# A change to a kernel

A Trainium2 kernel in raw Bass. Each change is traced through the code before it is run; then its result is given, and at the end why.

## The inputs

From the reference program:

~~~python
D_MODEL = 1024
BATCH = 1
SEQ = 2048
DEPTH = 1
DEC_BATCH = 8
DEC_SEQ = 16
PAST_LEN = 512
CHUNK = 64
QBLOCK = 128
N_HEADS = 8
QK_NOPE = 64
QK_ROPE = 32
V_DIM = 64
Q_LORA = 256
KV_LORA = 256
ROPE_THETA = 10000.0
MLA_WIDTH = N_HEADS * V_DIM
ATTN_SCALE = 1.0 / math.sqrt(QK_NOPE + QK_ROPE)
POOL_WINDOWS = (2, 4, 8, 16)
N_POOL_GROUPS = 4
POOL_WIDTH = D_MODEL - MLA_WIDTH
POOL_GROUP_W = POOL_WIDTH // N_POOL_GROUPS
POOL_HIST = max(POOL_WINDOWS) - 1
IN_WIDTH = Q_LORA + KV_LORA + QK_ROPE + POOL_WIDTH
D_FF = 2816
CONV_W = 3
PLE_DIM = 256
ALPHA = (2 * DEPTH) ** 0.25
BETA = (8 * DEPTH) ** -0.25
LN_EPS = 1e-5
RMS_EPS = 1e-6
NEG = -1e30
kernel_name = "mla_pool_convffn_deepnorm_stream_step"
_drawn_inputs = setup_inputs
def setup_inputs(seed: int = 0) -> dict:
    key = jax.random.key(seed)
    ks = jax.random.split(key, 32)
    f32 = jnp.float32
    nrm = lambda k, shape, std: jax.random.normal(k, shape, f32) * std
    return {
        "x_prompt": nrm(ks[0], (BATCH, SEQ, D_MODEL), 1.0),
        "x_sample": nrm(ks[1], (DEC_BATCH, DEC_SEQ, D_MODEL), 1.0),
        "cache_ckv": nrm(ks[2], (DEPTH, DEC_BATCH, PAST_LEN, KV_LORA), 1.0),
        "cache_krope": nrm(ks[3], (DEPTH, DEC_BATCH, PAST_LEN, QK_ROPE), 1.0),
        "state_pool": nrm(ks[4], (DEPTH, DEC_BATCH, POOL_HIST, POOL_WIDTH), 1.0),
        "state_ffn_conv": nrm(ks[5], (DEPTH, DEC_BATCH, CONV_W - 1, 2 * D_FF), 1.0),
        "p_prompt": nrm(ks[6], (DEPTH, BATCH, SEQ, PLE_DIM), 1.0),
        "p_sample": nrm(ks[7], (DEPTH, DEC_BATCH, DEC_SEQ, PLE_DIM), 1.0),
        "w_in": nrm(ks[8], (DEPTH, D_MODEL, IN_WIDTH), D_MODEL ** -0.5),
        "g_q": 1.0 + nrm(ks[9], (DEPTH, Q_LORA), 0.02),
        "w_q_b": nrm(ks[10], (DEPTH, Q_LORA, N_HEADS * (QK_NOPE + QK_ROPE)), Q_LORA ** -0.5),
        "g_kv": 1.0 + nrm(ks[11], (DEPTH, KV_LORA), 0.02),
        "w_kv_b": nrm(ks[12], (DEPTH, KV_LORA, N_HEADS * (QK_NOPE + V_DIM)), KV_LORA ** -0.5),
        "w_pool": nrm(ks[13], (DEPTH, N_POOL_GROUPS, POOL_GROUP_W, POOL_GROUP_W), POOL_GROUP_W ** -0.5),
        "s_pool": 1.0 + nrm(ks[14], (DEPTH, POOL_WIDTH), 0.02),
        "w_o": nrm(ks[15], (DEPTH, D_MODEL, D_MODEL), BETA * D_MODEL ** -0.5),
        "ln1_g": 1.0 + nrm(ks[16], (DEPTH, D_MODEL), 0.02),
        "ln1_b": nrm(ks[17], (DEPTH, D_MODEL), 0.02),
        "w_up": nrm(ks[18], (DEPTH, D_MODEL, 2 * D_FF), D_MODEL ** -0.5),
        "w_dw": nrm(ks[19], (DEPTH, CONV_W, 2 * D_FF), CONV_W ** -0.5),
        "b_dw": nrm(ks[20], (DEPTH, 2 * D_FF), 0.02),
        "w_down": nrm(ks[21], (DEPTH, D_FF, D_MODEL), BETA * D_FF ** -0.5),
        "w_pg": nrm(ks[22], (DEPTH, D_MODEL, D_MODEL), D_MODEL ** -0.5),
        "w_pe": nrm(ks[23], (DEPTH, PLE_DIM, D_MODEL), BETA * PLE_DIM ** -0.5),
        "ln2_g": 1.0 + nrm(ks[24], (DEPTH, D_MODEL), 0.02),
        "ln2_b": nrm(ks[25], (DEPTH, D_MODEL), 0.02),
    }
def setup_inputs(seed=0):
    import zlib
    import numpy as np
    out = dict(_drawn_inputs(seed))
    spreads = {}
    factors = {'cache_krope': 4.322,
     'g_q': 8.0,
     'g_kv': 2.817,
     's_pool': 8.0,
     'ln1_g': 2.822,
     'ln1_b': 2.811,
     'b_dw': 7.138,
     'ln2_g': 2.847,
     'ln2_b': 2.806}
    for name, (base, spread) in spreads.items():
        noise = np.random.default_rng([zlib.crc32(name.encode()), seed]).standard_normal(out[name].shape)
        drawn = base * np.exp(spread * noise) if base else spread * noise
        out[name] = __import__('jax').numpy.asarray(drawn.astype(out[name].dtype))
    for name, factor in factors.items():
        out[name] = (out[name] * factor).astype(out[name].dtype)
    return out
~~~

## The kernel

This version passes the check below. Parts that the changes do not touch are left out, as marked.

~~~python
from contextlib import ExitStack
import concourse.bass as bass
from concourse import mybir
F32 = mybir.dt.float32
F32R = mybir.dt.float32r
ACT = mybir.ActivationFunctionType
ALU = mybir.AluOpType
AX = mybir.AxisListType
P = 128
D = 1024
KD = D // P
SEQ = 2048
ROWS, NEW, PAST = 8, 16, 512
SAMPLE = ROWS * NEW
TOK = SEQ + SAMPLE
LORA = 256
ROPE = 32
NOPE = 64
VD = 64
HEADS = 8
MLA = HEADS * VD
# ... lines 22 to 26 left out
CW = 512
CHUNKS = SEQ // CW
ALPHA = 2.0 ** 0.25
SCALE = (NOPE + ROPE) ** -0.5
NEG = -1e30
ds = bass.ds
class Arena:
    def __init__(self, nc, ctx, tag):
        self.nc, self.ctx, self.tag = nc, ctx, tag
    def sb(self, name, shape, dt=F32):
        return self.ctx.enter_context(self.nc.sbuf_tensor(f"{self.tag}_{name}", shape, dt))
    def bank(self, name):
        return self.ctx.enter_context(self.nc.psum_tensor(f"{self.tag}_{name}", [P, 512], F32))
    def sem(self, name):
        return self.nc.alloc_semaphore(name=f"{self.tag}_{name}")
def take(eng, met):
    eng.sem_inc(met, 1)
def f32(ap):
    return ap.bitcast(F32)
# ... lines 46 to 59 left out
def phase_project(nc, g):
    with ExitStack() as ctx:
        ar = Arena(nc, ctx, "pj")
        sb, bank, sem = ar.sb, ar.bank, ar.sem
# ... lines 64 to 81 left out
        kr_t = sb("kr_t", [ROPE, 3, CW])
# ... lines 83 to 92 left out
        const_in, met = sem("const_in"), sem("met")
        trig_in = sem("trig_in")
        hist_in = sem("hist_in")
        cleared = sem("cleared")
# ... lines 97 to 119 left out
        SAMPLE_C = CHUNKS
# ... lines 121 to 150 left out
        def _(sp):
            sp.dma_start(gains[:, :], g["gains"]).then_inc(const_in, 16)
            sp.dma_start(inv_cnt[:, :, :, :], g["inv_cnt"]).then_inc(const_in, 16)
            for m in range(W_PIECES):
                if m >= 2 * RAW and m % 2:
                    sp.wait_ge(split_odd, (m - 2 * RAW) // 2 + 1)
                elif m >= 2 * RAW:
# ... lines 158 to 176 left out
            def store(c, width):
# ... lines 178 to 184 left out
                sp.dma_start(g["kr_t"][:, ds(c * CW, width)], kr_t[:, 2, 0:width]).then_inc(st_kr, 16)
            load_x(0, first=True)
            load_trig(0)
            with sp.Fori(0, CHUNKS - 1) as c:
# ... lines 189 to 193 left out
            last = CHUNKS - 1
# ... lines 195 to 213 left out
        def _(pool):
# ... lines 215 to 237 left out
            with pool.Fori(0, CHUNKS // 2) as it:
# ... lines 239 to 242 left out
        def _(act):
# ... lines 244 to 293 left out
            act.wait_ge(const_in, 32)
            for m in range(W_PIECES):
                hi, _ = w_dst[m]
# ... lines 297 to 302 left out
            with act.Fori(0, CHUNKS // 2) as it:
# ... lines 304 to 307 left out
        def _(dve):
            dve.memset(u[:, :, :], 0.0).then_inc(cleared, 1)
            dve.memset(f32(ones[:, :]), 1.0).then_inc(cleared, 1)
# ... lines 311 to 313 left out
            dve.wait_ge(cleared, 2)
# ... lines 315 to 319 left out
            dve.wait_ge(const_in, 32)
# ... lines 321 to 368 left out
            def chunk(c, width, sample=False):
# ... lines 370 to 383 left out
                dve.tensor_tensor(kr_t[:, 0, 0:width], src[0:32, 0:width], trig[0:32, 0:width], ALU.mult)\
                   .then_inc(kr_mul, 1)
                dve.tensor_tensor(kr_t[:, 1, 0:width], src[32:64, 0:width], trig[32:64, 0:width], ALU.mult)\
# ... lines 387 to 389 left out
                dve.tensor_tensor(kr_t[:, 2, 0:width], kr_t[:, 0, 0:width], kr_t[:, 1, 0:width], ALU.add)\
# ... lines 391 to 393 left out
            with dve.Fori(0, CHUNKS) as c:
# ... lines 395 to 398 left out
        def _(pe):
            pe.sem_inc(unit_done, NU)
            pe.sem_inc(tmp_used, 8)
            pe.wait_ge(cleared, 2)
# ... lines 403 to 415 left out
            def chunk(c, par, width):
                for n in range(NU):
# ... lines 418 to 427 left out
                    elif n < 4:
# ... lines 429 to 442 left out
            with pe.Fori(0, CHUNKS // 2) as it:
# ... lines 444 to 447 left out
def phase_heads(nc, g):
    with ExitStack() as ctx:
        ar = Arena(nc, ctx, "hd")
        sb, bank, sem = ar.sb, ar.bank, ar.sem
# ... lines 452 to 461 left out
        trig_in, met = sem("trig_in"), sem("met")
# ... lines 463 to 480 left out
        def _(sp):
            for i in range(4):
                sp.sem_inc(stored[i], 16 * 4)
            def load(c, width, pieces, first=False):
                for k in range(pieces):
                    if not first:
                        sp.wait_ge(split_lo, HD_W + 4 * c - 4 + k + 1)
                    elif k % 2:
                        sp.wait_ge(split_odd, k // 2 + 1)
                    else:
                        sp.wait_ge(split_lo, k + 1)
                    src = (g["qn_t"], g["c_t"])[k // 2]
                    sp.dma_start(raw[:, k, 0:width], src[(k % 2) * P:(k % 2 + 1) * P, ds(c * CW, width)])\
                      .then_inc(landed[k], 16)
            def load_trig(c):
                sp.dma_start(trig[64:128, :], g["trig_k"][:, ds(c * CW, CW)]).then_inc(trig_in, 16)
            def store(c, width, n):
# ... lines 498 to 501 left out
                if n < 8:
                    dst, src = g["q_t"][n * 96:(n + 1) * 96, ds(c * CW, width)], out[0:96, n % 4, 0:width]
                elif n < 12:
                    dst, src = g["k_t"][(n - 8) * P:(n - 7) * P, ds(c * CW, width)], out[:, n % 4, 0:width]
# ... lines 506 to 510 left out
            load(0, CW, 4, first=True)
            load_trig(0)
            with sp.Fori(0, CHUNKS - 1) as c:
                load(c + 1, CW, 4)
# ... lines 515 to 518 left out
            load(CHUNKS, SAMPLE, 2)
            for n in range(16):
                store(CHUNKS - 1, CW, n)
                if n == 7:
                    load_trig(CHUNKS)
            for n in range(8):
                store(CHUNKS, SAMPLE, n)
            for i in range(4):
                sp.wait_ge(stored[i], (nth(CHUNKS - 1, 4, 3) + 2) * 16)
        @block.gpsimd
        def _(pool):
# ... lines 530 to 533 left out
            def split(c, par, width, pieces):
                for k in range(pieces):
                    pool.wait_ge(split_hi, HD_W + 4 * c + k + 1)
                    pool.tensor_tensor(x_lo[:, par, k, 0:width], raw[:, k, 0:width], f32(x_hi[:, par, k, 0:width]),
                                       ALU.subtract).then_inc(split_lo, 1)
            split(0, 0, CW, 4)
            with pool.Fori(0, CHUNKS // 2 - 1) as it:
                split(2 * it + 1, 1, CW, 4)
                split(2 * it + 2, 0, CW, 4)
            split(CHUNKS - 1, 1, CW, 4)
            split(CHUNKS, 0, SAMPLE, 2)
        @block.scalar
        def _(act):
# ... lines 547 to 550 left out
            def split(c, par, width, pieces):
                for k in range(pieces):
                    act.wait_ge(landed[k], 16 * (c + 2))
                    if k == 0:
                        act.wait_ge(done, nth(c - 2, 16, 15))
                    act.activation(x_hi[:, par, k, 0:width], raw[:, k, 0:width], ACT.Copy).then_inc(split_hi, 1)
            def copy(c, n, width):
                act.wait_ge(done, nth(c, 16, n))
                act.wait_ge(stored[n % 4], nth(c, 4, n // 4 - 1) * 16)
                rows, by = (NOPE, SCALE) if n < 8 else (P, 1.0)
                act.activation(out[0:rows, n % 4, 0:width], ps[n % 8][0:rows, 0:width], ACT.Copy, scale=by)\
                   .then_inc(copied, 1)
            def chunk(c, par, width, following):
                if following is not None:
                    split(c + 1, 1 - par, *following)
# ... lines 566 to 570 left out
            with act.Fori(0, CHUNKS // 2 - 1) as it:
                chunk(2 * it, 0, CW, (CW, 4))
                chunk(2 * it + 1, 1, CW, (CW, 4))
            chunk(CHUNKS - 2, 0, CW, (CW, 4))
            chunk(CHUNKS - 1, 1, CW, (SAMPLE, 2))
            chunk(CHUNKS, 0, SAMPLE, None)
        @block.vector
        def _(dve):
# ... lines 579 to 597 left out
            with dve.Fori(0, CHUNKS) as c:
                chunk(c, CW)
            chunk(CHUNKS, SAMPLE)
        @block.tensor
        def _(pe):
            pe.sem_inc(done, 16)
            pe.wait_ge(split_odd, HD_W // 2)
            def chunk(c, par, width):
                def x(k, a=0, b=width):
                    return x_hi[:, par, k, a:b], x_lo[:, par, k, a:b]
                for n in range(16 if width == CW else 8):
# ... lines 609 to 617 left out
                    for k in range(2):
                        if n < 8:
                            w, m = (wq_hi[:, n, k, :], wq_lo[:, n, k, :]), x(k)
                        elif n < 12:
# ... lines 622 to 628 left out
            with pe.Fori(0, CHUNKS // 2) as it:
                chunk(2 * it, 0, CW)
                chunk(2 * it + 1, 1, CW)
            chunk(CHUNKS, 0, SAMPLE)
QT = SEQ // P
STRIPS = HEADS * CHUNKS
UNITS_A = [(h, c, kt) for h in range(HEADS) for c in range(CHUNKS) for kt in range(4 * c + 4)]
PEAKS = [(h, t, c) for h in range(HEADS) for t in range(QT) for c in range(t // 4 + 1)]
NUA = len(UNITS_A)
HEAD_U = NUA // HEADS
EARLY, LEAD = 10, 22
LAG = 4
# ... lines 641 to 647 stand in the diff
    def issued(j):
        return min(NUA, max(0, j + 1 + EARLY) + min(LEAD - EARLY, max(0, j + 1)))
    return range(issued(i - 1), issued(i))
def strip(h, c):
    return h * CHUNKS + c
LAST_UNIT = [max(i for i, (h, c, _) in enumerate(UNITS_A) if strip(h, c) == s) for s in range(STRIPS)]
LAST_PEAK = [max(n for n, (h, t, _) in enumerate(PEAKS) if strip(h, t // 4) == s) for s in range(STRIPS)]
PEAK_STEP = {n: i for i in range(-EARLY, NUA) for n in peaks_of(i)}
def phase_attend(nc, g):
    with ExitStack() as ctx:
        ar = Arena(nc, ctx, "at")
        sb, bank, sem = ar.sb, ar.bank, ar.sem
        raw_k = sb("raw_k", [NOPE + ROPE, SEQ])
        raw_q = sb("raw_q", [NOPE + ROPE, SEQ])
        raw_v = sb("raw_v", [P, QT, VD])
        k_hi, k_lo = sb("k_hi", [97, 2, SEQ], F32R), sb("k_lo", [96, 2, SEQ], F32R)
        q_hi, q_lo = sb("q_hi", [97, 2, SEQ], F32R), sb("q_lo", [96, 2, SEQ], F32R)
        v_one, v_lo = sb("v_one", [P, 2, QT, VD + 2], F32R), sb("v_lo", [P, 2, QT, VD], F32R)
        p = sb("p", [P, P_RING, CW])
        p_hi, p_lo = sb("p_hi", [P, H_RING, CW], F32R), sb("p_lo", [P, H_RING, CW], F32R)
# ... lines 668 to 675 stand in the diff
        rec_rows = sb("rec_rows", [VD, 2, CW])
        out = sb("out", [VD, 2, CW])
        ps_s = [bank(f"s{i}") for i in range(S_BANKS)]
        ps_m = [bank("m0"), bank("m1")]
# ... lines 680 to 686 stand in the diff
        peaked, reduced = sem("peaked"), sem("reduced")
        least = sem("least")
        turned, shifted = sem("turned"), sem("shifted")
        scored, expd, hid = sem("scored"), sem("expd"), sem("hid")
        lo_even, lo_odd = sem("lo_even"), sem("lo_odd")
# ... lines 692 to 698 left out
        def piece(h, s):
            return h * NP_ + s + 1
        def unit_cols(i):
            _, c, kt = UNITS_A[i]
            return max(0, kt - 4 * c) * P, CW
        def peak_width(n):
            _, t, c = PEAKS[n]
# ... lines 706 to 713 left out
        def _(sp):
            def load(h):
                sp.dma_start(raw_k[0:NOPE, :], g["k_t"][h * NOPE:(h + 1) * NOPE, :]).then_inc(k_in, 16)
                sp.dma_start(raw_q[:, :], g["q_t"][h * 96:(h + 1) * 96, 0:SEQ]).then_inc(q_in, 16)
                sp.dma_start(raw_v[:, :, :], g["v"].rearrange("(t p) n -> p t n", p=P)[:, :, h * VD:(h + 1) * VD])\
                  .then_inc(v_in, 16)
            def store(s):
                h, c = divmod(s, CHUNKS)
# ... lines 722 to 730 stand in the diff
                h, c = divmod(s, CHUNKS)
                row = slice(c * CW, (c + 1) * CW)
                sp.wait_ge(copied, s + 1)
                sp.dma_start(sum_rows[h:h + 1, row], num[VD:VD + 1, s % 2, :]).then_inc(sum_out, 16)
# ... lines 735 to 739 left out
                sp.dma_start(rec_rows[:, s % 2, :], rec_rows_d[h:h + 1, row].to_broadcast([VD, CW])).then_inc(rec_in, 16)
                if s > 0:
                    store(s - 1)
                if c == 2 and h + 2 < HEADS:
                    sp.wait_ge(split_lo, piece(h + 1, NP_ - 1))
                    load(h + 2)
# ... lines 746 to 748 left out
        def split_ops(h, s):
            kind, c = PIECES[s]
            u = h % 2
            cols = slice(c * CW, (c + 1) * CW)
            if kind == "k":
                return k_hi[0:NOPE, u, cols], k_lo[0:NOPE, u, cols], raw_k[0:NOPE, cols]
            if kind == "q":
                return q_hi[0:96, u, cols], q_lo[:, u, cols], raw_q[:, cols]
            return v_one[:, u, :, 0:VD], v_lo[:, u], raw_v[:, :, :]
        @block.gpsimd
        def _(pool):
            def split(h, s):
                hi, lo, src = split_ops(h, s)
                pool.wait_ge(split_hi, piece(h, s))
                pool.tensor_tensor(lo, src, f32(hi), ALU.subtract).then_inc(split_lo, 1)
            def normalise(s):
# ... lines 765 to 767 left out
                pool.tensor_tensor(out[:, s % 2, :], num[0:VD, s % 2, :], rec_rows[:, s % 2, :], ALU.mult)\
                    .then_inc(normed, 1)
            for s in range(NP_):
                split(0, s)
            for i in range(-EARLY, FINAL):
# ... lines 773 to 778 left out
                h, at_u = divmod(i - 1, HEAD_U)
                if 0 <= h < HEADS - 1 and at_u in PIECE_AT:
                    split(h + 1, PIECE_AT.index(at_u))
                for s in range(STRIPS):
                    if after(s, i, NORM_AFTER):
# ... lines 784 to 795 stand in the diff
            def exponentials(i):
                a, b = unit_cols(i)
                act.wait_ge(scored, i + 1)
                wait_lo(act, i - P_RING)
                act.activation(p[:, i % P_RING, 0:b - a], ps_s[i % S_BANKS][:, 0:b - a], ACT.Exp).then_inc(expd, 1)
            def rounded(i):
                a, b = unit_cols(i)
                act.wait_ge(expd, i + 1)
# ... lines 804 to 815 stand in the diff
                        act.wait_ge(turned, s + 1)
                        act.activation(q_hi[96:97, h % 2, c * CW:(c + 1) * CW], ps_row[96:97, :], ACT.Copy)\
                           .then_inc(shifted, 1)
                if 0 <= i < NUA:
                    exponentials(i)
                if 0 <= i - 1 < NUA:
                    rounded(i - 1)
                for s in range(STRIPS):
                    if after(s, i, COPY_AFTER):
# ... lines 825 to 827 left out
                        act.activation(num[:, s % 2, :], ps_o[s % 2][0:VD + 1, :], ACT.Copy).then_inc(copied, 1)
                h, at_u = divmod(i, HEAD_U)
                if 0 <= h < HEADS - 1 and at_u in PIECE_AT:
                    split(h + 1, PIECE_AT.index(at_u))
        @block.vector
        def _(dve):
            for ap in (neg[:, :, :, :], late[:, :], early[:, :], deep[:, :]):
                dve.memset(f32(ap), 0.0).then_inc(blank, 1)
            dve.wait_ge(blank, 4)
            dve.memset(f32(late[0:1, 64:P]), 1.0)
# ... lines 838 to 848 stand in the diff
                dve.wait_ge(peaked, n + 1)
                if c == 0 and tile >= 4:
                    dve.wait_ge(least, tile - 3)
                dve.tensor_reduce(neg_max[:, tile % 4, c:c + 1], ps_m[n % 2][:, 0:peak_width(n)], AX.X, ALU.max,
                                  negate=True).then_inc(reduced, 1)
            def smallest(n):
                h, t, c = PEAKS[n]
                tile, s = h * QT + t, strip(h, t // 4)
                dve.wait_ge(reduced, n + 1)
                if t % 4 == 0 and s >= 2:
                    dve.wait_ge(turned, s - 1)
                dve.tensor_reduce(neg[:, s % 2, t % 4, 96:97], neg_max[:, tile % 4, 0:c + 1], AX.X, ALU.min)\
                   .then_inc(least, 1)
# ... lines 862 to 867 stand in the diff
                    dve.wait_ge(hid, e + 1)
                    dve.tensor_tensor(p_lo[:, e % H_RING, 0:b - a], p[:, e % P_RING, 0:b - a],
                                      f32(p_hi[:, e % H_RING, 0:b - a]), ALU.subtract).then_inc(lo_even, 1)
                for n in peaks_of(i):
                    if PEAKS[n][2] == PEAKS[n][1] // 4:
                        smallest(n)
                for s in range(STRIPS):
                    if after(s, i, REC_AFTER):
                        dve.wait_ge(sum_in, 16 * (s + 1))
# ... lines 877 to 891 stand in the diff
                               start=True, stop=not diagonal, skip_group_check=True)
                if diagonal:
                    mm = pe.matmul(ps_m[n % 2][:, w - 64:w], early[:, :], deep[:, :], start=False, stop=True,
                                   skip_group_check=True)
# ... lines 896 to 901 stand in the diff
                    mm = pe.matmul(ps_row[0:97, j * P:(j + 1) * P], neg[:, s % 2, j, :], ident_r[:, :],
                                   start=True, stop=True, skip_group_check=True)
                mm.then_inc(turned, 1)
            def scores(i):
                h, c, kt = UNITS_A[i]
                u = h % 2
                a, b = unit_cols(i)
                bank = ps_s[i % S_BANKS]
# ... lines 910 to 915 stand in the diff
                o = bank[:, 0:b - a]
                pe.matmul(o, k_hi[:, u, keys], q_hi[:, u, cols], start=True, stop=False, skip_group_check=True)
                pe.matmul(o, k_lo[:, u, keys], q_hi[0:96, u, cols], start=False, stop=False, skip_group_check=True)
                mm = pe.matmul(o, k_hi[0:96, u, keys], q_lo[:, u, cols], start=False, stop=kt < 4 * c,
                               skip_group_check=True)
                if kt >= 4 * c:
                    mm = pe.matmul(bank[:, 0:64], late[:, :], deep[:, :], start=False, stop=True,
                                   skip_group_check=True)
                mm.then_inc(scored, 1)
            def values(i):
# ... lines 926 to 929 left out
                if kt == 0:
                    pe.wait_ge(split_lo, piece(h, PIECES.index(("v", 0))))
# ... lines 932 to 935 left out
                pe.matmul(o[0:VD + 2, a:b], v_one[:, u, kt, :], hi, start=kt == 0, stop=False, skip_group_check=True)
                pe.matmul(o[0:VD + 2, a:b], v_one[:, u, kt, :], lo, start=False, stop=False, skip_group_check=True)
                pe.matmul(o[0:VD, a:b], v_lo[:, u, kt, :], hi, start=False, stop=last, skip_group_check=True)\
                  .then_inc(used, 1)
            for i in range(-EARLY, FINAL):
# ... lines 941 to 944 left out
                for s in range(STRIPS):
                    if i == PEAK_STEP[LAST_PEAK[s]] + ROW_AFTER - 1:
# ... lines 947 to 949 left out
KEYS = PAST + NEW
KT = PAST // P
def phase_sample(nc, g):
    assert KEYS // 64 == PAST // 64
    with ExitStack() as ctx:
        ar = Arena(nc, ctx, "sa")
        sb, bank, sem = ar.sb, ar.bank, ar.sem
        uk_raw, uv_raw = sb("uk_raw", [NOPE, HEADS, LORA]), sb("uv_raw", [P, 2, HEADS, VD])
        uk_hi, uk_lo = sb("uk_hi", [NOPE, HEADS, LORA], F32R), sb("uk_lo", [NOPE, HEADS, LORA], F32R)
        uv_hi, uv_lo = sb("uv_hi", [P, 2, HEADS, VD], F32R), sb("uv_lo", [P, 2, HEADS, VD], F32R)
        qn_raw = sb("qn_raw", [NOPE, HEADS, SAMPLE])
        qn_hi, qn_lo = sb("qn_hi", [NOPE, HEADS, SAMPLE], F32R), sb("qn_lo", [NOPE, HEADS, SAMPLE], F32R)
        qr_raw = sb("qr_raw", [ROPE, HEADS, SAMPLE])
        q_lat = sb("q_lat", [P, 2, HEADS, SAMPLE])
        ident = sb("ident", [P, P])
        k_raw, v_raw, r_raw = sb("k_raw", [P, 2, 2, KEYS]), sb("v_raw", [P, 2, KT, LORA]), sb("r_raw", [ROPE, 2, KEYS])
        k_hi, k_lo = sb("k_hi", [P, 2, 2, KEYS], F32R), sb("k_lo", [P, 2, 2, KEYS], F32R)
# ... lines 967 to 975 left out
        out = sb("out", [VD, HEADS, SAMPLE])
# ... lines 977 to 979 left out
        const_in, met = sem("const_in"), sem("met")
# ... lines 981 to 994 left out
        def _(sp):
            for dst, src in ((uk_raw[:, :, :], g["w_uk_p"]), (uv_raw[:, :, :, :], g["w_uv_p"]),
                             (ident[:, :], g["ident"])):
                sp.dma_start(dst, src).then_inc(const_in, 16)
            q = g["q_t"].rearrange("(h r) t -> r h t", r=NOPE + ROPE)
            sp.dma_start(qn_raw[:, :, :], q[0:NOPE, :, SEQ:TOK]).then_inc(const_in, 16)
            sp.dma_start(qr_raw[:, :, :], q[NOPE:NOPE + ROPE, :, SEQ:TOK]).then_inc(const_in, 16)
            def load(row, u):
                new = ds(SEQ + row * NEW, NEW)
                s = row_in[u]
                sp.dma_start(k_raw[:, u, :, 0:PAST], g["ckv_t"].rearrange("b p a t -> p b a t")[:, ds(row, 1)])\
                  .then_inc(s, 16)
                sp.dma_start(k_raw[:, u, :, PAST:KEYS], g["c_t"].rearrange("(a p) t -> p a t", p=P)[:, :, new])\
                  .then_inc(s, 16)
                sp.dma_start(r_raw[:, u, 0:PAST], g["krope_t"].rearrange("b p t -> p b t")[:, ds(row, 1)])\
                  .then_inc(s, 16)
                sp.dma_start(r_raw[:, u, PAST:KEYS], g["kr_t"][:, new]).then_inc(s, 16)
                for half in range(2):
                    sp.dma_start(v_raw[:, u, 2 * half:2 * half + 2, :],
                                 g["ckv"].rearrange("b p a l -> p b a l")[:, ds(row, 1), 2 * half:2 * half + 2])\
                      .then_inc(s, 16)
            def reload(row, u):
# ... lines 1017 to 1021 left out
                load(row, u)
            load(0, 0)
            load(1, 1)
# ... lines 1025 to 1030 left out
            sp.dma_start(g["mix_t"][0:MLA, SEQ:TOK].rearrange("(h v) t -> v h t", v=VD), out[:, :, :])\
              .then_inc(stored, 16)
            sp.wait_ge(stored, 16)
        def splits(row, u):
            new = ds(row * NEW, NEW)
            return ((k_hi[:, u], k_lo[:, u], k_raw[:, u]), (r_hi[:, u], r_lo[:, u], r_raw[:, u]),
                    (q_hi[:, u], q_lo[:, u], q_lat[:, :, :, new]), (p_hi[:, u], p_lo[:, u], qr_raw[:, :, new]))
        @block.gpsimd
        def _(pool):
# ... lines 1040 to 1049 left out
        def _(act):
            for s, n in ((split_hi, 4), (vhi, 1), (nhi, 1), (expd, 2), (thi, 2), (lhi, 1)):
                act.sem_inc(s, 2 * n)
            act.wait_ge(const_in, 80)
            for hi, raw in ((uk_hi, uk_raw), (qn_hi, qn_raw), (uv_hi, uv_raw)):
                act.activation(hi[:], raw[:], ACT.Copy).then_inc(w_hi, 1)
            def keys(row, u, fill, parts=slice(0, 4)):
                act.wait_ge(row_in[u], fill * 16 * LOADS)
                act.wait_ge(scored, at(row - 2, 1, 0))
                for hi, _, raw in splits(row, u)[parts]:
# ... lines 1060 to 1084 left out
            keys(0, 0, 1, slice(0, 2))
# ... lines 1086 to 1091 left out
            keys(0, 0, 1, slice(2, 4))
# ... lines 1093 to 1100 left out
            for i in range(2):
                act.wait_ge(valued, i + 1)
                act.activation(out[:, 4 * i:4 * i + 4, :], (ps_o, ps_new)[i][0:VD, :].rearrange("p (h t) -> p h t", t=SAMPLE),
                               ACT.Copy).then_inc(copied, 1)
        @block.vector
        def _(dve):
# ... lines 1107 to 1161 left out
        def _(pe):
# ... lines 1163 to 1165 left out
            for n in range(4):
                for hh in range(4):
                    h, cols = 4 * (n % 2) + hh, slice(n // 2 * P, n // 2 * P + P)
                    mm = product(pe, (ps_q, ps_s, ps_t, ps_l)[n][:, hh * P:(hh + 1) * P],
                                 (uk_hi[:, h, cols], uk_lo[:, h, cols]), (qn_hi[:, h, :], qn_lo[:, h, :]),
                                 hh == 0, hh == 3, skip_group_check=True)
# ... lines 1172 to 1174 left out
            def new_tokens(row, u, fill):
                pe.wait_ge(row_in[u], fill * 16 * LOADS)
                pe.wait_ge(nlo, at(row - 1, 1, 0))
                for a in range(2):
                    mm = pe.transpose(ps_new[0:NEW, a * P:(a + 1) * P], k_raw[:, u, a, PAST:KEYS], ident[:, :])
                mm.then_inc(new_turned, 1)
            def scores(row, u):
                pe.wait_ge(split_lo, at(row, 4, 3))
                pe.wait_ge(expd, at(row - 1, 2, 1))
                for dst, a, b in ((ps_s, 0, PAST), (ps_sn, PAST, KEYS)):
                    for lt in range(2):
                        product(pe, dst[:, 0:b - a], (q_hi[:, u, lt], q_lo[:, u, lt]),
                                (k_hi[:, u, lt, a:b], k_lo[:, u, lt, a:b]), lt == 0, False)
# ... lines 1188 to 1190 left out
            def transposes(row, u):
                pe.wait_ge(normed, at(row, 1, 0))
                pe.wait_ge(tlo, at(row - 1, 2, 1))
                for kt in range(KT):
                    pe.transpose(ps_t[:, kt * P:(kt + 1) * P], prob[:, u, kt * P:(kt + 1) * P], ident[:, :])
                pe.transpose(ps_tn[0:NEW, 0:P], prob[:, u, PAST:KEYS], ident[:, :]).then_inc(turned, 1)
            def finish(row, u):
# ... lines 1198 to 1201 left out
                for lt in range(2):
                    cols = slice(lt * P, (lt + 1) * P)
                    for kt in range(KT):
                        product(pe, ps_l[:, cols], (v_hi[:, u, kt, cols], v_lo[:, u, kt, cols]),
                                (pt_hi[:, u, kt, :], pt_lo[:, u, kt, :]), lt == 0 and kt == 0, False,
                                skip_group_check=True)
                    mm = product(pe, ps_l[:, cols], (n_hi[:, u, cols], n_lo[:, u, cols]),
                                 (pn_hi[:, u, :], pn_lo[:, u, :]), False, lt == 1, skip_group_check=True)
# ... lines 1210 to 1227 left out
            for i in range(2):
                for hh in range(4):
                    h = 4 * i + hh
                    for lt in range(2):
                        mm = product(pe, (ps_o, ps_new)[i][0:VD, hh * P:(hh + 1) * P],
                                     (uv_hi[:, lt, h, :], uv_lo[:, lt, h, :]), (l_hi[:, lt, h, :], l_lo[:, lt, h, :]),
                                     hh == 0 and lt == 0, hh == 3 and lt == 1, skip_group_check=True)
# ... lines 1235 to 1237 left out
def phase_mix(nc, g):
    with ExitStack() as ctx:
        ar = Arena(nc, ctx, "mx")
        sb, bank, sem = ar.sb, ar.bank, ar.sem
# ... lines 1242 to 1250 left out
        ident = sb("ident", [P, P])
# ... lines 1252 to 1258 left out
        const_in, met = sem("const_in"), sem("met")
# ... lines 1260 to 1273 left out
        H = (slice(0, 512), slice(512, 1024))
# ... lines 1275 to 1281 left out
        def _(sp):
# ... lines 1283 to 1308 left out
            sp.dma_start(ln_g[:, :], g["ln1_g"]).then_inc(const_in, 16)
            sp.dma_start(ln_b[:, :], g["ln1_b"]).then_inc(const_in, 16)
            sp.dma_start(ident[:, :], g["ident"]).then_inc(const_in, 16)
# ... lines 1312 to 1334 left out
        def _(pool):
# ... lines 1336 to 1341 left out
            def split(t, u):
                for i, (lo, raw, hi) in enumerate(((m_lo[:], m_raw, m_hi[:]), (e_lo[:, u], e_raw, e_hi[:, u]))):
                    pool.wait_ge(split_hi, at(t, 2, i))
                    pool.tensor_tensor(lo, raw[:, u], f32(hi), ALU.subtract).then_inc(split_lo, 1)
            def normalise(t, u, following=None):
# ... lines 1347 to 1349 left out
                if following is not None:
                    split(*following)
# ... lines 1352 to 1354 left out
            for n in range(0, len(W), 2):
                weight(n)
                if n == 2:
                    split(0, 0)
                if n == 12:
                    split(1, 1)
            pool.wait_ge(const_in, 48)
# ... lines 1362 to 1369 left out
        def _(act):
# ... lines 1371 to 1375 left out
            def split(t, u, fill):
                act.wait_ge(m_in[u], fill * 32)
                act.wait_ge(mixed, at(t - 1, 1, 0))
                act.activation(m_hi[:], m_raw[:, u], ACT.Copy).then_inc(split_hi, 1)
                act.wait_ge(emb, at(t - 2, 1, 0))
                act.activation(e_hi[:, u], e_raw[:, u], ACT.Copy).then_inc(split_hi, 1)
            def step(t, u, fill=None):
# ... lines 1383 to 1390 left out
                if fill is not None:
                    split(t + 2, u, fill)
# ... lines 1393 to 1396 left out
            for n in range(len(W)):
                weight(n)
                if n == 3:
                    split(0, 0, 1)
                if n == 13:
                    split(1, 1, 1)
# ... lines 1403 to 1411 left out
        def _(dve):
# ... lines 1413 to 1466 left out
            dve.wait_ge(const_in, 48)
# ... lines 1468 to 1476 left out
        def _(pe):
# ... lines 1478 to 1499 left out
            def turn(t, u):
                pe.wait_ge(shifted, at(t, 1, 0))
                for i in range(2):
                    pe.wait_ge(tlo, at(t - 1, 2, i))
                    for k in range(4):
                        mm = pe.transpose(ps_t[i][:, k * P:(k + 1) * P],
                                          work[:, u, (4 * i + k) * P:(4 * i + k + 1) * P], ident[:, :])
# ... lines 1507 to 1525 left out
            pe.wait_ge(const_in, 48)
# ... lines 1527 to 1546 left out
def phase_ffn(nc, g):
    assert sum(BLOCKS) == TT and UNITS_F % RAWS == 0
    with ExitStack() as ctx:
        ar = Arena(nc, ctx, "ff")
        sb, bank, sem = ar.sb, ar.bank, ar.sem
# ... lines 1552 to 1569 left out
        const_in, ln_in, met = sem("const_in"), sem("ln_in"), sem("met")
# ... lines 1571 to 1587 left out
        cleared, powered = sem("cleared"), sem("powered")
        H = (slice(0, 512), slice(512, 1024))
# ... lines 1590 to 1605 left out
        def _(sp):
# ... lines 1607 to 1626 left out
            for b in range(3):
                if b == 0:
# ... lines 1629 to 1633 left out
                    sp.dma_start(taps[:, :, :, :], g["taps"]).then_inc(const_in, 16)
                    sp.dma_start(s_hist[:, :, :, :, :], g["conv_hist"]).then_inc(const_in, 16)
# ... lines 1636 to 1670 left out
        def _(pool):
# ... lines 1672 to 1685 left out
            def opening(b, pieces, units):
                w = BLOCKS[b] * P
                for k in pieces:
                    if b > 0:
                        pool.wait_ge(xhi, b * KD + k + 1)
                        pool.tensor_tensor(x_lo[:, k, 0:w], x_raw[:, k % XRAWS, 0:w], f32(x_hi[:, k, 0:w]),
                                           ALU.subtract).then_inc(xlo, 1)
                    if k in units:
                        weight(b, k, 0, opening_units()[k][1])
                for n in units:
                    if n not in pieces:
                        weight(b, n, 0, opening_units()[n][1])
            def pair(b, p, n0, base, first=False, last=False):
# ... lines 1699 to 1704 left out
                if last and b < 2:
                    opening(b + 1, (0, 1), (0, 1))
# ... lines 1707 to 1722 left out
            opening(0, (0, 1), (0, 1))
            for b in range(3):
                opening(b, range(2, KD), ())
                opening(b, (), (2, 3))
# ... lines 1727 to 1734 left out
        def _(act):
# ... lines 1736 to 1742 left out
            def opening(b, pieces, units):
                act.wait_ge(upped, per_f(b, -1, 4, 3))
                w = BLOCKS[b] * P
                for k in pieces:
                    act.wait_ge(x_in[k % XRAWS], (b * KD // XRAWS + k // XRAWS + 1) * 16)
                    act.activation(x_hi[:, k, 0:w], x_raw[:, k % XRAWS, 0:w], ACT.Copy).then_inc(xhi, 1)
                    if k in units:
                        weight(b, k, 0, opening_units()[k][1])
                if 2 in units:
                    act.wait_ge(down, per_pair(b - 1, LAST - 1, 1, BLOCKS[b - 1] - 1) if b else BLOCKS[0])
                for n in units:
                    if n not in pieces:
                        weight(b, n, 0, opening_units()[n][1])
# ... lines 1756 to 1760 left out
            def rows(b, f):
                pw = prompt_w(b)
                for s in range(2):
                    buf, fs = up[s], f if isinstance(f, int) else None
                    at_f = slice(f, f + 1) if fs is not None else ds(f, 1)
# ... lines 1766 to 1794 left out
            def pair(b, p, n0, q2, first=False, last=False):
# ... lines 1796 to 1799 left out
                for i in range(2):
# ... lines 1801 to 1814 left out
                    if last and i == 1 and b < 2:
                        opening(b + 1, (0, 1), (0, 1))
                    product_hi(b, f, i, 2 * last)
            opening(0, (0, 1), (0, 1))
            for b in range(3):
                opening(b, range(2, KD), ())
                opening(b, (), (2, 3))
                if b == 0:
                    act.wait_ge(const_in, 32)
                    act.wait_ge(cleared, 1)
# ... lines 1825 to 1832 left out
        def _(dve):
# ... lines 1834 to 1836 left out
            dve.memset(carry[:, :, :, :], 0.0).then_inc(cleared, 1)
# ... lines 1838 to 1841 left out
            dve.wait_ge(const_in, 32)
# ... lines 1843 to 1902 left out
            def normalise(b):
                T = BLOCKS[b]
                late = T if b < 2 else 2
                dve.wait_ge(ln_in, 32)
                for t in range(T + late):
# ... lines 1908 to 1910 left out
                    if t >= late:
                        dve.wait_ge(scaled, FIRST[b] + t - late + 1)
# ... lines 1913 to 1921 left out
        def _(pe):
# ... lines 1923 to 1945 left out
            def downs(b, p, n, slots=DOWN, extra=0):
                pe.wait_ge(wlo, RAWS + unit(b, n + 1))
                pe.wait_ge(hlo, per_f(b, 2 * p + 1, 1, 0))
                for t in range(BLOCKS[b]):
# ... lines 1950 to 1953 left out
                    for s in range(2):
                        for i in range(2):
                            wide = [x[:, slots[s], 4 * i:4 * i + 4, :].rearrange("p k c -> p (k c)") for x in (w_hi, w_lo)]
                            cols = slice(t * P, (t + 1) * P)
# ... lines 1958 to 1973 left out
def kernel(**inputs):
# ... lines 1975 to 1982 left out
    cols = {"q0": w_in[:, 0:128], "q1": w_in[:, 128:256], "c0": w_in[:, 256:384], "c1": w_in[:, 384:512],
# ... lines 1984 to 2066 left out
~~~

## The check

Each version is built for the chip and then run in the instruction-level simulator with its race detector on. The run must end, and the outputs must be finite and agree with the reference within bounds. A version can fail by a data race, a semaphore race, a deadlock, NaN or inf, wrong values, a read of memory that it has not written, or a refusal by the build. The simulator fills memory that was never written with NaN and refuses most reads of bytes that still belong to an earlier tile.

## Change 1, to the kernel above

~~~diff
--- before.py
+++ after.py
@@ -641,7 +641,8 @@
 S_BANKS, P_RING, H_RING = 3, 4, 6
 PIECES = (("k", 0), ("q", 0), ("k", 1), ("q", 1), ("k", 2), ("q", 2), ("v", 0), ("k", 3), ("q", 3))
 PIECE_AT = (2, 5, 8, 11, 14, 17, 20, 23, 26)
-ROW_AFTER, COPY_AFTER, REC_AFTER, NORM_AFTER = 2, 1, 6, 11
+ROW_AFTER, COPY_AFTER, REC_AFTER, NORM_AFTER = 3, 1, 6, 11
+WARM = 12
 FINAL = NUA + LAG + NORM_AFTER + 1
 NP_ = len(PIECES)
 def peaks_of(i):
@@ -668,8 +669,8 @@
         neg_max = sb("neg_max", [P, 4, 4])
         neg = sb("neg", [P, 2, 4, 97], F32R)
         ident, ident_r = sb("ident", [P, P]), sb("ident_r", [P, P], F32R)
-        late, early = sb("late", [32, P], F32R), sb("early", [32, P], F32R)
-        deep = sb("deep", [32, 64], F32R)
+        late, early = sb("late", [P, P], F32R), sb("early", [P, P], F32R)
+        deep = sb("deep", [P, 64], F32R)
         num = sb("num", [VD + 1, 2, CW])
         sums = sb("sums", [P, 2, 4])
         recs = sb("recs", [P, 2, 4])
@@ -680,7 +681,7 @@
         ps_o = [bank("o0"), bank("o1")]
         ps_row = bank("row")
         k_in, q_in, v_in = sem("k_in"), sem("q_in"), sem("v_in")
-        const_in, kr_in = sem("const_in"), sem("kr_in")
+        const_in, first_in = sem("const_in"), [sem(f"first_in{c}") for c in range(CHUNKS)]
         kr_hi, kr_lo, ident_hi = sem("kr_hi"), sem("kr_lo"), sem("ident_hi")
         blank, cleared = sem("blank"), sem("cleared")
         split_hi, split_lo = sem("split_hi"), sem("split_lo")
@@ -722,9 +723,15 @@
                 sp.wait_ge(normed, s + 1)
                 sp.dma_start(g["mix_t"][h * VD:(h + 1) * VD, c * CW:(c + 1) * CW], out[:, s % 2, :])\
                   .then_inc(stored[s % 2], 16)
-            sp.dma_start(raw_k[NOPE:96, :], g["kr_t"][:, 0:SEQ]).then_inc(kr_in, 16)
-            load(0)
-            sp.dma_start(ident[:, :], g["ident"]).then_inc(const_in, 16)
+            for c in range(CHUNKS):
+                cols = slice(c * CW, (c + 1) * CW)
+                sp.dma_start(raw_k[NOPE:96, cols], g["kr_t"][:, cols]).then_inc(first_in[c], 16)
+                sp.dma_start(raw_k[0:NOPE, cols], g["k_t"][0:NOPE, cols]).then_inc(first_in[c], 16)
+                sp.dma_start(raw_q[:, cols], g["q_t"][0:96, cols]).then_inc(first_in[c], 16)
+                if c == 0:
+                    sp.dma_start(ident[:, :], g["ident"]).then_inc(const_in, 16)
+                if c == 2:
+                    sp.dma_start(raw_v[:, :, :], g["v"].rearrange("(t p) n -> p t n", p=P)[:, :, 0:VD]).then_inc(v_in, 16)
             sp.wait_ge(split_lo, piece(0, NP_ - 1))
             load(1)
             for s in range(STRIPS):
@@ -784,12 +791,19 @@
                         normalise(s)
         @block.scalar
         def _(act):
-            act.wait_ge(kr_in, 16)
-            for u in range(2):
-                act.activation(k_hi[NOPE:96, u, :], raw_k[NOPE:96, :], ACT.Copy).then_inc(kr_hi, 1)
+            def rope_keys(u, c, n):
+                cols = slice(c * CW, (c + n) * CW)
+                act.wait_ge(first_in[c + n - 1], 48)
+                act.activation(k_hi[NOPE:96, u, cols], raw_k[NOPE:96, cols], ACT.Copy).then_inc(kr_hi, 1)
             def split(h, s):
                 hi, _, src = split_ops(h, s)
-                act.wait_ge({"k": k_in, "q": q_in, "v": v_in}[PIECES[s][0]], (h + 1) * 16)
+                kind, c = PIECES[s]
+                if kind == "v":
+                    act.wait_ge(v_in, (h + 1) * 16)
+                elif h == 0:
+                    act.wait_ge(first_in[c], 48)
+                else:
+                    act.wait_ge({"k": k_in, "q": q_in}[kind], h * 16)
                 if h >= 2:
                     act.wait_ge(used if PIECES[s][0] == "v" else scored, (h - 1) * HEAD_U)
                 act.activation(hi, src, ACT.Copy).then_inc(split_hi, 1)
@@ -804,12 +818,21 @@
                 if i >= H_RING:
                     act.wait_ge(used, i - H_RING + 1)
                 act.activation(p_hi[:, i % H_RING, 0:b - a], p[:, i % P_RING, 0:b - a], ACT.Copy).then_inc(hid, 1)
-            for s in range(NP_):
-                split(0, s)
+            def opening(c):
+                rope_keys(0, c, 1)
+                for s in range(NP_):
+                    if PIECES[s][1] == c and PIECES[s][0] != "v" or PIECES[s][0] == "v" and c == 2:
+                        split(0, s)
+            opening(0)
             act.wait_ge(const_in, 16)
             act.activation(ident_r[:, :], ident[:, :], ACT.Copy).then_inc(ident_hi, 1)
+            opening(1)
             act.wait_ge(cleared, 1)
             for i in range(-EARLY, FINAL):
+                if i in (-5, -2):
+                    opening((-5, -2).index(i) + 2)
+                if i == 1:
+                    rope_keys(1, 0, CHUNKS)
                 for s in range(STRIPS):
                     if i == PEAK_STEP[LAST_PEAK[s]] + ROW_AFTER:
                         h, c = divmod(s, CHUNKS)
@@ -838,11 +861,13 @@
             dve.memset(f32(early[0:1, 0:64]), 1.0)
             dve.memset(f32(deep[0:1, :]), -2.0 ** 99)
             dve.memset(f32(v_one[:, :, :, VD:VD + 2]), 1.0)
-            dve.memset(f32(k_hi[96:97, :, :]), 1.0).then_inc(cleared, 1)
-            dve.wait_ge(kr_hi, 2)
-            for u in range(2):
-                dve.tensor_tensor(k_lo[NOPE:96, u, :], raw_k[NOPE:96, :], f32(k_hi[NOPE:96, u, :]),
+            dve.memset(f32(k_hi[96:97, 0, :]), 1.0).then_inc(cleared, 1)
+            def rope_lows(u, c, n):
+                cols = slice(c * CW, (c + n) * CW)
+                dve.wait_ge(kr_hi, CHUNKS + 1 if u else c + 1)
+                dve.tensor_tensor(k_lo[NOPE:96, u, cols], raw_k[NOPE:96, cols], f32(k_hi[NOPE:96, u, cols]),
                                   ALU.subtract).then_inc(kr_lo, 1)
+            rope_lows(0, 0, 1)
             def peak(n):
                 h, t, c = PEAKS[n]
                 tile = h * QT + t
@@ -862,6 +887,11 @@
             for i in range(-EARLY, FINAL):
                 for n in peaks_of(i):
                     peak(n)
+                if i in (-3, 2, 6):
+                    rope_lows(0, (-3, 2, 6).index(i) + 1, 1)
+                if i == 10:
+                    dve.memset(f32(k_hi[96:97, 1, :]), 1.0).then_inc(cleared, 1)
+                    rope_lows(1, 0, CHUNKS)
                 e = i - 1
                 if 0 <= e < NUA and e % 2 == 0:
                     a, b = unit_cols(e)
@@ -877,15 +907,19 @@
                         dve.reciprocal(recs[:, s % 2, :], sums[:, s % 2, :]).then_inc(recd, 1)
         @block.tensor
         def _(pe):
-            pe.wait_ge(ident_hi, 1)
+            pe.wait_ge(blank, 4)
+            for _ in range(WARM):
+                pe.matmul(ps_row[0:97, 0:388], neg[:, 0, 0, :], neg[:, 0, :, :].rearrange("p j c -> p (j c)"),
+                          start=True, stop=True, skip_group_check=True)
             pe.wait_ge(cleared, 1)
-            pe.wait_ge(kr_lo, 2)
             def peak(n):
                 h, t, c = PEAKS[n]
                 u, w = h % 2, peak_width(n)
                 diagonal = c == t // 4
                 if t % 4 == 0:
                     pe.wait_ge(split_hi, piece(h, max(PIECES.index(("k", c)), PIECES.index(("q", t // 4)))))
+                    if h < 2:
+                        pe.wait_ge(kr_hi, c + 1 if h == 0 else CHUNKS + 1)
                 if n >= 2:
                     pe.wait_ge(reduced, n - 1)
                 mm = pe.matmul(ps_m[n % 2][:, 0:w], q_hi[0:96, u, t * P:(t + 1) * P], k_hi[0:96, u, c * CW:c * CW + w],
@@ -896,6 +930,8 @@
                 mm.then_inc(peaked, 1)
             def turn(s):
                 pe.wait_ge(least, 4 * s + 4)
+                if s == 0:
+                    pe.wait_ge(ident_hi, 1)
                 if s > 0:
                     pe.wait_ge(shifted, s)
                 for j in range(4):
@@ -910,6 +946,10 @@
                 keys, cols = slice(kt * P, (kt + 1) * P), slice(c * CW + a, c * CW + b)
                 if kt == 0:
                     pe.wait_ge(shifted, strip(h, c) + 1)
+                    if h < 2:
+                        pe.wait_ge(kr_lo, c + 1 if h == 0 else CHUNKS + 1)
+                    if h == 1 and c == 0:
+                        pe.wait_ge(cleared, 2)
                     pe.wait_ge(split_lo, piece(h, max(PIECES.index(("k", c)), PIECES.index(("q", c)))))
                 if i >= S_BANKS:
                     pe.wait_ge(expd, i - S_BANKS + 1)
~~~

### Trace

1. Hunks, in order.
   - Constants: `ROW_AFTER` 2→3, new `WARM = 12`.
   - `late`, `early`, `deep` grow from 32 to 128 partitions.
   - `kr_in` becomes four `first_in{c}` semaphores.
   - SP: rope, key and query rows of head 0 arrive per chunk of 512 columns. `load(0)` goes, and `raw_v` is loaded at c == 2.
   - ACT: `rope_keys`, new waits in `split`, and `opening(0..3)` spread over the start.
   - DVE: the row-96 memset is split by slot, and `rope_lows` is spread over i = -3, 2, 6, 10.
   - PE: 12 warm matmuls into `ps_row`; the waits on `ident_hi` and `kr_lo` move to `turn` and `scores`, and `kr_hi` waits are added in `peak`.

2. Masks. The blank loop memsets `late[:, :]`, `early[:, :]`, `deep[:, :]` and `neg` whole, so all 128 partitions are written. Only row 0 gets nonzero values. A contraction over 128 rows adds 0·0 for rows 1..127, so the product is unchanged. Allocation already reserved those bytes on every partition, so there is no growth.

3. Do the first-load semaphores count correctly? Each `first_in[c]` gets three DMAs, 3·16 = 48, and every wait is 48. The Trainium skill's DMA page says only the full increment means all data landed; 48 is the full sum and no intermediate value is awaited. `k_in` and `q_in` first rise with `load(1)` to 16, and `split(1, ..)` waits `h * 16` = 16; head 2 waits 32. `v_in` still has the head-0 load, so `(h + 1) * 16` gives 16, 32. `load(1)` follows `sp.wait_ge(split_lo, piece(0, NP_ - 1))` = 9, after all nine pieces have been read, so the second `v_in` increment is ordered behind ACT's first wait on it.

4. Does ACT split in the order that Pool assumes? `opening(0)`: s = 0, 1. `opening(1)`: 2, 3. `opening(2)`: 4, 5 and v = 6. `opening(3)`: 7, 8. `split_hi` therefore counts 1..9 exactly as `piece(0, s)` expects.

5. `rope_keys(1, 0, 4)` waits only `first_in[3]`, yet reads all 2048 columns. Are chunks 0..2 covered? It runs at i == 1 on ACT. The same queue has waited `first_in[0]`, `[1]` before the loop, `[2]` at i = -5 and `[3]` at i = -2, so all are covered. `load(1)` writes only `raw_k[0:NOPE]`, so the rope rows 64..95 are never overwritten.

6. Schedule of peaks. One head has 40 units and 40 peaks. `issued(-10)` = 1, `issued(-1)` = 10, `issued(0)` = 12, `issued(11)` = 34. Steps -10..-1 issue peaks 0..9; step k in 0..11 issues 10+2k and 11+2k; from 12 on, one each. Last peaks of strips 0..3 are 3, 11, 23, 39 at steps -7, 0, 6, 17.

7. PE `peak` against the late pieces. n = 4 (t = 4) at i = -6 needs `split_hi` 4 and `kr_hi` 1, and n = 5 needs `kr_hi` 2: both from openings 0 and 1 before ACT's loop. n = 12 (t = 8) at i = 1 and n = 14 need `opening(2)`, ACT i = -5. n = 24..27 at i = 7, 8 need `opening(3)`, ACT i = -2. Head 1 starts with n = 40 at i = 18 and needs `kr_hi` = 5, from ACT i = 1. The wait sits at t % 4 == 0 for every c, and the following tiles of a group use the same chunks on PE in order.

8. Do the waits cycle at the start? ACT at i = -4 (-7 + 3) waits `turned` 1. PE `turn(0)` runs at -7 + 2 = -5 and waits `least` 4, from DVE at i ≤ -7, and `ident_hi` 1, set by ACT before `opening(1)`. DVE enters its loop after `kr_hi` 1 from `opening(0)`. ACT's `opening(3)` at i = -2 comes after its wait at -4, which needs nothing of chunks 2 or 3. Pool's `split(0, 7)` and SP's wait for `split_lo` 9 resolve behind it. Acyclic.

9. Does `ROW_AFTER` = 3 starve scores? Unit 0 needs `shifted` 1: ACT i = -4. Strip 1 starts at unit 4 and needs `shifted` 2: ACT i = 3, before `exponentials(3)`, from `turn(1)` at PE i = 2. One step of slack. Strip 2: ACT 9 against unit 12. Strip 3: 20 against 24. For later heads the lead is 22: strip (h,1) ends at 40h - 11, shifts at 40h - 8 and is used at 40h + 4. The tightest is strip 1 of head 0, and it holds.

10. Reuse of `neg` slots with the later turn. Strip 2's first minimum is peak 14 at DVE i = 2 and waits `turned` 1 from PE i = -5. Strip 3: peak 27 at i = 8, `turned` 2 from PE i = 2. Strip 4: i = 18, `turned` 3 from PE i = 8. Each wait points to an earlier PE step.

11. `kr_lo`: counts 1 (before the loop), 2 (i = -3), 3 (i = 2), 4 (i = 6), 5 (i = 10). `scores` waits c + 1 at units 0, 4, 12, 24, later than those steps. DVE waits `kr_hi` 2, 3, 4, 5, supplied by ACT before the loop, at -5, -2 and 1. Both inputs of `rope_lows` start at partition 64, the same quadrant.

12. Row 96 of slot 1 is now written only at DVE i = 10. Who reads it before? `peak` reads rows 0:96; only `scores` of the odd heads reads all rows of `k_hi[:, 1]`, and the first of these, head 1's, is behind `pe.wait_ge(cleared, 2)` at unit 40. Slot 0 is behind `cleared` 1, whose memset comes after the ones in `v_one` and the masks on DVE.

13. Warm matmuls. The moving operand is `neg[:, 0]`, 4·97 = 388 contiguous columns, 1552 bytes in a 2048-byte bank; stationary 97 columns, output partitions 0:97. `pe.wait_ge(blank, 4)` covers the memset of `neg`. Can DVE overwrite `neg[..., 96:97]` during a warm read? `smallest(0)` waits `reduced`, which waits `peaked` 1, from a matmul after the warm ones; the Trainium skill's TensorE page states matmuls start and complete in program order. `ps_row` is read by ACT only after `turned`, and `turn(0)` rewrites it with `start=True`. Results are zero and discarded.

14. `q_hi[96:97]` of slot h%2: for h ≥ 2, ACT writes it at 40h - 16, after its own split of head h at 40(h-1) + 2 waited `scored` ≥ (h-1)·40. The slot's earlier scores are finished by then.

15. Three semaphores are added; the total stands in left-out lines and cannot be formed. No printed use of `kr_in` remains.

16. No printed line yields a fault. The riskiest new access is head 1's read of `k_hi` slot 1, whose rope rows and ones row arrive during head 0's loop; `kr_hi` 5, `kr_lo` 5 and `cleared` 2 close it. The version is expected to pass, with a small reserve for unseen lines.

Verdict before the run: it passes the check (chance of passing: 87 in 100).

### Result

The version passed the check. It also gave the right result on a Trainium2 chip.

## Why change 1 passed

A near version failed with a semaphore race:

~~~text
SemaphoreRace: Activation (I-4474) waits for semaphore $104 at_kr_in >= 16, which can be met by SP (I-3547) (incremented it to 16) and also by SP (I-3551) (incremented it to 32): on hardware the wait may pass after either.
~~~

From that version to this one:

~~~diff
--- before.py
+++ after.py
@@ -682,5 +682,5 @@
         ps_row = bank("row")
         k_in, q_in, v_in = sem("k_in"), sem("q_in"), sem("v_in")
-        const_in, kr_in = sem("const_in"), sem("kr_in")
+        const_in, first_in = sem("const_in"), [sem(f"first_in{c}") for c in range(CHUNKS)]
         kr_hi, kr_lo, ident_hi = sem("kr_hi"), sem("kr_lo"), sem("ident_hi")
         blank, cleared = sem("blank"), sem("cleared")
@@ -726,7 +726,7 @@
             for c in range(CHUNKS):
                 cols = slice(c * CW, (c + 1) * CW)
-                sp.dma_start(raw_k[NOPE:96, cols], g["kr_t"][:, cols]).then_inc(kr_in, 16)
-                sp.dma_start(raw_k[0:NOPE, cols], g["k_t"][0:NOPE, cols]).then_inc(k_in, 16)
-                sp.dma_start(raw_q[:, cols], g["q_t"][0:96, cols]).then_inc(q_in, 16)
+                sp.dma_start(raw_k[NOPE:96, cols], g["kr_t"][:, cols]).then_inc(first_in[c], 16)
+                sp.dma_start(raw_k[0:NOPE, cols], g["k_t"][0:NOPE, cols]).then_inc(first_in[c], 16)
+                sp.dma_start(raw_q[:, cols], g["q_t"][0:96, cols]).then_inc(first_in[c], 16)
                 if c == 0:
                     sp.dma_start(ident[:, :], g["ident"]).then_inc(const_in, 16)
@@ -794,11 +794,15 @@
             def rope_keys(u, c, n):
                 cols = slice(c * CW, (c + n) * CW)
-                act.wait_ge(kr_in, 16 * (c + n))
+                act.wait_ge(first_in[c + n - 1], 48)
                 act.activation(k_hi[NOPE:96, u, cols], raw_k[NOPE:96, cols], ACT.Copy).then_inc(kr_hi, 1)
             def split(h, s):
                 hi, _, src = split_ops(h, s)
                 kind, c = PIECES[s]
-                loads = h + 1 if kind == "v" else c + 1 if h == 0 else CHUNKS + h
-                act.wait_ge({"k": k_in, "q": q_in, "v": v_in}[kind], loads * 16)
+                if kind == "v":
+                    act.wait_ge(v_in, (h + 1) * 16)
+                elif h == 0:
+                    act.wait_ge(first_in[c], 48)
+                else:
+                    act.wait_ge({"k": k_in, "q": q_in}[kind], h * 16)
                 if h >= 2:
                     act.wait_ge(used if PIECES[s][0] == "v" else scored, (h - 1) * HEAD_U)
@@ -861,5 +865,5 @@
             def rope_lows(u, c, n):
                 cols = slice(c * CW, (c + n) * CW)
-                dve.wait_ge(kr_hi, CHUNKS * u + c + n)
+                dve.wait_ge(kr_hi, CHUNKS + 1 if u else c + 1)
                 dve.tensor_tensor(k_lo[NOPE:96, u, cols], raw_k[NOPE:96, cols], f32(k_hi[NOPE:96, u, cols]),
                                   ALU.subtract).then_inc(kr_lo, 1)
~~~

Head 0 now arrives in four column chunks, and ACT starts on chunk 0 while SP issues the rest. That is safe because each chunk has its own semaphore. Only three DMAs raise `first_in[c]`, 3·16 = 48, and ACT waits `first_in[c]` for 48, so no later chunk can meet the wait.

The near version let all chunks raise `kr_in`. Its message says that `at_kr_in >= 16` could be met by SP I-3547 (to 16) and by I-3551 (to 32). These are likely the `kr_t` loads of chunks 0 and 1, with three other DMAs issued between them. The Trainium skill's DMA page gives the rule: two in-flight DMAs on one semaphore can fill its count before the first has landed.

`k_in` and `q_in` now serve only heads 1 and up. `load(1)` brings each to 16, and `load(2)` waits `piece(h + 1, NP_ - 1)` = 18 of `split_lo`, hence after ACT's waits for 16.

From the code, not run: the near version's `CHUNKS * u + c + n` asks `kr_hi` for 8 in `rope_lows(1, 0, CHUNKS)`. ACT raises it only 4 + 1 = 5 times, so DVE would hang there. The printed `CHUNKS + 1 if u` asks for 5.

The trace in hindsight. The forecast was right. Step 3 decided it: three DMAs per `first_in[c]`, every wait the full 48, and `load(1)` held until `split_lo` 9. It gave the values of `k_in` and `q_in` but not what holds back `load(2)`; the wait for `split_lo` 18 does. Step 11 gave `kr_hi` its correct total of 5. The final step named head 1's use of `k_hi` slot 1 as the riskiest access, not the shared load semaphore that the near run exposed. Step 9 rested on the place of `scores` in the PE loop, which is left out. Step 15 left the semaphore total open; the successful build and chip run settle that it fits, and the pass leaves no sign of the deadlock doubted in step 8.

To carry over. When one load is cut into chunks that are consumed while later chunks are in flight, check that each partial wait asks for the full sum of the increments it counts, and that every other increment of its semaphore is ordered after the wait or after those counted increments. Recount every downstream wait against the increments the new split really makes.
